# A change to a kernel

A Trainium2 kernel in raw Bass. Each change is traced through the code before it is run; then its result is given, and at the end why.

## The inputs

From the reference program:

~~~python
D_MODEL = 1024
BATCH = 1
SEQ = 256
DEPTH = 2
GRID_W = 64
N_MIXERS = 2
NA_HEADS = 16
NA_HEAD_DIM = D_MODEL // NA_HEADS
NA_KH = 8
NA_KW = 16
DA_HEADS = 8
DA_HEAD_DIM = D_MODEL // (2 * DA_HEADS)
Q_BLOCK = 128
T5_BUCKETS = 32
T5_MAX_DIST = 128
D_FF = 2816
CONV_WIDTH = 3
PLE_DIM = 256
N_NORMS = 5
N_A_LAYERS = (DEPTH + 1) // 2
N_B_LAYERS = DEPTH // 2
EPS = 1e-6
DEPTH_2 = 1
HG_HEADS = 4
HG_KDIM = 128
HG_VDIM = 128
HG_FDIM = HG_HEADS * HG_KDIM
HG_WIDTH = HG_HEADS * HG_VDIM
CHUNK = 64
MLA_HEADS = 4
Q_LORA = 256
KV_LORA = 128
NOPE_DIM = 128
ROPE_DIM = 64
V_DIM = 128
QK_DIM = NOPE_DIM + ROPE_DIM
MLA_WIDTH = MLA_HEADS * V_DIM
QBLOCK = 128
ROPE_THETA = 10000.0
MIX_WIDTH = HG_WIDTH + MLA_WIDTH
IN_SIZES = (HG_FDIM, HG_FDIM, HG_WIDTH, HG_WIDTH, Q_LORA, KV_LORA, ROPE_DIM)
IN_WIDTH = sum(IN_SIZES)
_drawn_inputs = setup_inputs
def setup_inputs(seed=0):
    out = dict(first_inputs(seed))
    for name, value in second_inputs(seed + 1).items():
        if name != "x":
            out[name + "_2"] = value
    return out
def setup_inputs(seed=0):
    import zlib
    import numpy as np
    out = dict(_drawn_inputs(seed))
    spreads = {}
    factors = {'ffn_conv_b': 3.507,
     'ln_ffn1_2': 8.0,
     'ln_mix_2': 6.291,
     'hg_out_norm_2': 26.36,
     'q_a_norm_2': 8.0,
     'kv_a_norm_2': 24.4,
     'ln_ffn2_2': 27.742,
     'ln_ple_2': 64.0,
     'ln_final_2': 8.238,
     'p_2': 3.441,
     'w_ple_gate_2': 5.162,
     'w_ple_proj_2': 3.444}
    for name, (base, spread) in spreads.items():
        noise = np.random.default_rng([zlib.crc32(name.encode()), seed]).standard_normal(out[name].shape)
        drawn = base * np.exp(spread * noise) if base else spread * noise
        out[name] = __import__('jax').numpy.asarray(drawn.astype(out[name].dtype))
    for name, factor in factors.items():
        out[name] = (out[name] * factor).astype(out[name].dtype)
    return out
~~~

## The kernel

This version passes the check below. Parts that the changes do not touch are left out, as marked.

~~~python
from contextlib import ExitStack
import math
import numpy as np
import concourse.bass as bass
from concourse import mybir
ALU = mybir.AluOpType
ACT = mybir.ActivationFunctionType
F32 = mybir.dt.float32
F32R = mybir.dt.float32r
I32 = mybir.dt.int32
AX = mybir.AxisListType
P = 128
S = 256
T = S // P
D = 1024
KT = D // P
BANK = 512
F = 2816
FT = F // P
FB = 256
STEPS = F // FB
EPS = 1e-6
# ... lines 23 to 27 left out
NA_HEADS, NA_DIM = 16, 64
# ... lines 29 to 35 left out
QK = NOPE + ROPE
# ... lines 37 to 43 left out
def plan(w):
# ... lines 45 to 47 left out
    B = {}
    count = {"g": 0, "h": 0, "used": 0, "down": 0, "acc": 0, "x": 0}
    ev = []
    E = {}
    cols = [0, 0]
    X = {}
    ACC = {}
    def stage(name, groups, parts=0):
        G[name] = count["g"]
        count["g"] += groups
        count["h"] += parts
        H[name] = count["h"]
    def add(src, k, n, key):
        if key == "used":
            count["used"] += 1
            key = ("used", count["used"])
        slabs.append((src, k, n, key))
    def t_slab(mat, c0, g):
        add(mat[:, c0:c0 + 256].rearrange("(k p) n -> p k n", p=P), KT, 256, ("bank", g))
    def n_slab(mat, kh, c0, n, key):
        add(mat[kh * 512:(kh + 1) * 512, c0:c0 + n].rearrange("(k p) n -> p k n", p=P), 4, n, key)
    def acc_slabs(mat, ph):
        a = ACC[ph] = count["acc"]
        count["acc"] += 4
        if PHASES[ph] == "mix":
            for i, key in enumerate(("used", "used", ("acc", a + 3), ("acc", a + 4))):
                n_slab(mat, 1 - i // 2, (i % 2) * 512, 512, key)
        else:
            for i, key in enumerate(("used", ("acc", a + 3), "used", ("acc", a + 4))):
                n_slab(mat, i % 2, (i // 2) * 512, 512, key)
    def norm_stage(ph, t):
        if PHASES[ph] != "ple":
# ... lines 80 to 95 stand in the diff
            stage(f"pp{ph}", 4)
        norm_stage(ph, 0)
        if ph == 0:
            stage("vec", 1)
        B[ph] = len(slabs)
        if kind in ("na", "da"):
# ... lines 102 to 108 left out
            for half in range(2):
                n_slab(mat, 0, 2 * D + half * 512, 512, "used")
                n_slab(mat, 1, 2 * D + half * 512, 512, ("bank", G[f"v{ph}.1"] + half))
            stage(f"qk{ph}", 8)
            for i in range(8):
                t_slab(mat, i % 2 * D + 256 * (i // 2), G[f"qk{ph}"] + i)
            stage(f"att{ph}", 2 * (NA_HEADS if kind == "na" else DA_HEADS))
            if kind == "da":
                event(f"o{ph}", 2 * DA_HEADS - 4, 1.0 / 128, 2 * DA_HEADS - 4)
                event(f"last_o{ph}", 4, 1.0 / 128, 4)
# ... lines 119 to 121 left out
            B[f"wo{ph}"] = len(slabs)
            acc_slabs(wo, ph)
        elif kind in ("ffn", "glu"):
            norm_stage(ph, 1)
            stage(f"up{ph}", FT - 1)
# ... lines 127 to 129 left out
            if kind == "ffn":
                a, a0, b, b0, c = w["ffn_w_in"][layer], 0, w["ffn_w_in"][layer], F, w["ffn_w_out"][layer]
            elif ph == 6:
                a, a0, b, b0, c = w["w1_gate_2"][0], 0, w["w1_up_2"][0], 0, w["w1_down_2"][0]
            else:
                a, a0, b, b0, c = w["w2_gate_2"][0], 0, w["w2_up_2"][0], 0, w["w2_down_2"][0]
            B[f"down{ph}"] = count["down"]
# ... lines 137 to 143 stand in the diff
            pr = w["ple_w_proj"][layer] if ph < 6 else w["w_ple_proj_2"][0]
            ga = w["ple_w_gate"][layer] if ph < 6 else w["w_ple_gate_2"][0]
            norm_stage(ph, 1)
            add(pr.rearrange("(k p) n -> p k n", p=P), 2, D, ("bank", G[f"pp{ph}"] + 3))
            acc_slabs(ga, ph)
        else:
            win = w["w_in_2"][0]
            for t in range(T):
                event(f"cq{t}", 1, 1.0 / QLORA, 1)
                event(f"ckv{t}", 1, 1.0 / KVLORA, 1)
            for t in range(T):
                event(f"hg{t}", HG_HEADS, 1.0 / HG_DIM, HG_HEADS)
            stage("c0", 1)
# ... lines 157 to 164 left out
            add(w["w_q_up_2"][0].rearrange("(k p) n -> p k n", p=P), 2, MLA_HEADS * QK, ("bank", G["q"] + 3))
            stage("kn", 2)
            stage("vm", 2)
            add(w["w_kv_up_2"][0].rearrange("(k p) n -> p k n", p=P), 1, MLA_HEADS * (NOPE + VD),
# ... lines 169 to 171 left out
            B["hq"] = len(slabs)
# ... lines 173 to 185 left out
            stage("ho", 2)
            stage("om", 2, 2)
            B["wo7"] = len(slabs)
# ... lines 189 to 195 stand in the diff
    n_slabs = len(slabs)
    ctx = ExitStack()
    with ctx:
        def sb(name, shape, dt=F32):
            return ctx.enter_context(nc.sbuf_tensor(name, shape, dt))
        def sem(name):
            return ctx.enter_context(nc.semaphore(name))
        acc = ctx.enter_context(nc.psum_tensor("acc", [P, 4, BANK], F32))
        work = ctx.enter_context(nc.psum_tensor("work", [P, WORK, BANK], F32))
# ... lines 205 to 207 left out
        x = sb("x", [P, T, D])
        xn = sb("xn", [P, T, D])
        h32 = sb("h32", [P, 2, BANK])
# ... lines 211 to 214 left out
        gb = sb("gb", [P, D])
# ... lines 216 to 219 left out
        ssq = sb("ssq", [P, n_cols])
        ms = sb("ms", [P, n_cols])
        rstd = sb("rstd", [P, n_cols])
# ... lines 223 to 233 left out
        def z(a, b, shape=None, parts=P):
            v = Z[0:parts, a:b]
            if shape is None:
                return v
            names = "abcd"[:len(shape)]
            return v.rearrange(f"p ({' '.join(names)}) -> p {' '.join(names)}",
                               **{n: s for n, s in zip(names[1:], shape[1:])})
        qT, kT, vtok = z(0, 2048, (KT, S)), z(2048, 4096, (KT, S)), z(4096, 6144, (T, D))
        bias = z(6144, 9216, (8, 384))
        sc = z(9216, 12288, (6, BANK))
        pts = h32
        cbuf, glu, hid32 = z(0, 512, (2, S)), z(512, 1024, (2, S)), z(1024, 1536, (2, S))
        pp, prow = z(2048, 4096, (T, D)), z(4096, 4608, (T, 256))
# ... lines 247 to 256 left out
        lbr, lbt = z(10752, 11776, (2, HGW)), z(11776, 12288)
        U = sb("U", [P, P])
        vrow, crow = z(9216, 9344), z(9344, 9600, (2, P))
# ... lines 260 to 265 stand in the diff
        hi_done, lo_done = sem("hi_done"), sem("lo_done")
        used, down_done, acc_full = sem("slab_used"), sem("down_done"), sem("acc_full")
        gate_full, gate_ready = sem("gate_full"), sem("gate_ready")
        bank_full = [sem(f"bank_full{i}") for i in range(WORK)]
        bank_free = [sem(f"bank_free{i}") for i in range(WORK)]
        x_loaded = [sem(f"x_loaded{i}") for i in range(T)]
# ... lines 272 to 279 left out
        sq_done, rstd_done = sem("sq_done"), sem("rstd_done")
        xn_ready, x_ready = sem("xn_ready"), sem("x_ready")
# ... lines 282 to 290 left out
        out_ready, stored = sem("out_ready"), sem("stored")
        dve_chain, pool_chain = sem("dve_chain"), sem("pool_chain")
        sems = {"used": used, "down": down_done, "acc": acc_full, "gate": gate_full}
# ... lines 294 to 337 left out
        def tap_rows(eng):
            for l in range(2):
                eng.dma_start(crow[0:3 * FT, l, :], w["ffn_conv_w"][l].rearrange("k (f p) -> (k f) p", p=P))\
                    .then_inc(taps_loaded, 16)
                eng.dma_start(crow[3 * FT:4 * FT, l, :], w["ffn_conv_b"][l].rearrange("(f p) -> f p", p=P))\
# ... lines 343 to 345 left out
        def _(sp):
            for t in range(T):
                sp.dma_start(x[:, t, :], w["x"][0, t * P:(t + 1) * P, :]).then_inc(x_loaded[t], 16)
            for n, (src, k, c, _) in enumerate(slabs):
                if n == RAW:
                    tap_rows(sp)
                if n >= RAW:
                    sp.wait_ge(lo_done, n - RAW + 1)
# ... lines 354 to 362 stand in the diff
            def link(ins):
                links[0] += 1
                ins.then_inc(pool_chain, 1)
                pool.wait_ge(pool_chain, links[0])
            def select(view, fill, steps, last):
                for i, (base, pattern, mult, op) in enumerate(steps):
                    ins = pool.affine_select(out=view, in_=view, compare_op=op, fill=fill, base=base,
                                             pattern=pattern, channel_multiplier=mult)
                    if last is not None and i == len(steps) - 1:
                        ins.then_inc(last, 1)
                    else:
                        link(ins)
            names, raised = list(E), [0]
# ... lines 376 to 384 stand in the diff
            def load_na_bias(h):
                for half in range(2):
                    src = bass.AP(w["na_rpb"].tensor, h * RPB_H * RPB_W + (4 + half) * RPB_W + 15 - 63,
                                  [[1, 64], [RPB_W, 6], [1, 64]])
                    pool.dma_start(bias[half * 64:half * 64 + 64, h % 8, :].rearrange("p (s c) -> p s c", s=6), src)\
                        .then_inc(bias_dma, 16)
            def window(h0, n):
                for half in range(2):
                    v = bias[half * 64:half * 64 + 64, h0:h0 + n, :].rearrange("p h (s c) -> p (h s) c", s=6)
                    select(v[:, :, 0:48], NEG, [(-55, [[0, 6 * n], [1, 48]], 1, ALU.is_ge)], None)
                    select(v[:, :, 16:64], NEG, [(71 - 16, [[0, 6 * n], [-1, 48]], -1, ALU.is_gt)],
                           bias_ready if half else None)
            link(pool.memset(ident[:, :], 0.0))
            select(ident[:, :], 1.0, [(0, [[-1, P]], 1, ALU.not_equal)], ident_ready)
            link(pool.memset(mhalf[:, :], -0.5))
# ... lines 400 to 403 left out
            powers("pre0.1")
# ... lines 405 to 416 left out
            link(pool.memset(causal[:, :], 0.0))
            select(causal[:, :], NEG, [(2 * P - 1, [[-1, 384]], -1, ALU.is_ge)], bias_ready)
            link(pool.memset(U[:, :], 1.0))
            select(U[:, :].rearrange("p (c r) -> p c r", c=2), 0.0,
                   [(0, [[CHUNK, 2], [1, CHUNK]], -1, ALU.is_ge), (0, [[-CHUNK, 2], [0, CHUNK]], 1, ALU.is_ge)],
# ... lines 422 to 428 stand in the diff
                ins = pool.tensor_copy(ebr[:, 255 - hi + 1:255 - lo + 1], tT[:, b:b + 1].to_broadcast([8, hi - lo]))
                if b:
                    ins = pool.tensor_copy(ebr[:, 255 + lo:255 + hi], tT[:, 16 + b:17 + b].to_broadcast([8, hi - lo]))
            link(ins)
# ... lines 433 to 437 left out
            for ph in range(1, 10):
                powers(f"pre{ph}.1")
# ... lines 440 to 442 left out
                if ph == 7:
# ... lines 444 to 449 left out
                    link(pool.memset(lmask[:, :, :], 1))
# ... lines 451 to 477 left out
                    link(pool.tensor_tensor(dv[:, :, 3, :], bv[:, :, 3, :], over(last[:, :, 2], CHUNK), ALU.add))
# ... lines 479 to 482 left out
        def _(act):
# ... lines 484 to 493 left out
            def square_sum(junk, v, col):
                act.activation(junk, v, ACT.Square, accum_out=ssq[:, col:col + 1]).then_inc(sq_done, 1)
# ... lines 496 to 503 left out
            def tile_parts(ph, t):
                if ph < 10:
# ... lines 506 to 523 stand in the diff
                feed(b + 6)
                pre(ph + 1, 0)
                tile_parts(ph + 1, 0)
                finish(1)
                feed(b + 7)
                pre(ph + 1, 1)
# ... lines 530 to 535 left out
            def qkv(ph, first_exps):
                b = B[ph]
                for t in range(T):
                    feed(b + 4 + 2 * t)
                    for half in range(2):
                        g = G[f"v{ph}.{t}"] + half
                        evac(g, vtok[:, t, half * 512:(half + 1) * 512], bank(g))
                for i in range(8):
                    feed(b + i + 7)
                    g = G[f"qk{ph}"] + i
                    f = slice(i // 2 * 2, i // 2 * 2 + 2)
# ... lines 547 to 552 left out
            def attention(ph, base):
# ... lines 554 to 561 left out
                def head_squares(u):
                    g = g0 + 2 * u + 1
                    full(act, g)
                    for t in range(T):
                        square_sum(xn[:, t, u * P:(u + 1) * P], bank(g)[:, (1 - t) * P:(2 - t) * P], E["o3"][1] + 2 * u + t)
                    act.wait_ge(sq_done, EV[E["last_o3"][0]][2] - 2 * DA_HEADS + 2 * (u + 1))
                    for t in range(T):
                        ins = act.activation(xn[:, t, u * P:(u + 1) * P], bank(g)[:, (1 - t) * P:(2 - t) * P], ACT.Copy)
# ... lines 570 to 589 left out
                        head_squares(u - 1)
                    feed(base + min(u + 1, 3))
                if maps == 2:
                    head_squares(n - 1)
            def ffn(ph, kind):
                b, c0 = B[ph], B[f"down{ph}"]
                feed(b + 3)
                for c in range(FT):
                    j, g = c // 2, up_bank(ph, c)
                    if c == FT - 1 and ple_next(ph):
                        part_hi_of(G[f"pT{ph + 1}"], aux_hi[:, 2:4, :])
                    if c % 2 == 0:
                        feed(b + 3 * j + 3)
                    if kind == "ffn":
                        act.wait_ge(conv_done, c0 + c + 1)
                        act.activation(glu[:, c % 2, :], cbuf[:, c % 2, :], ACT.Gelu_apprx_tanh).then_inc(act_done, 1)
                    else:
                        full(act, g)
                        act.activation(glu[:, c % 2, :], bank(g)[:, 0:S], ACT.Silu).then_inc(act_done, 1)
                    if c % 2 == 0:
                        feed(b + 3 * j + 4)
                    if c >= 2:
                        act.wait_ge(down_done, c0 + c - 1)
                    evacuated(act, g)
                    act.activation(aux_hi[:, c % 2, :], hid32[:, c % 2, :], ACT.Copy).then_inc(hid_hi_done, 1)
                    if c % 2 == 0 and c < FT - 2:
                        feed(b + 3 * j + 5)
                nb = b + 3 * STEPS
                if ple_next(ph):
                    feed(nb + 2)
                    if kind == "ffn":
                        post(ph, 0)
                        post(ph, 1)
# ... lines 623 to 629 left out
                    for t in range(T):
                        pre(ph + 1, t)
                else:
                    for t in range(T):
                        pre(ph + 1, t)
# ... lines 635 to 637 left out
            def gains(src, n):
                act.dma_start(gb[:, 0:n], bass.AP(src.tensor, src.offset, [[0, P], [1, n]])).then_inc(gb_loaded, 16)
            def mixer(b):
# ... lines 641 to 672 left out
                for t in range(T):
# ... lines 674 to 676 left out
                    act.activation(kin[:, t, :], bank(g), ACT.Sigmoid, scale=-1.0).then_inc(bank_free[g % WORK], 1)
# ... lines 678 to 700 left out
                for t in range(T):
                    act.activation(gate[:, t, :], acc[:, t, :], ACT.Silu).then_inc(gate_ready, 1)
# ... lines 703 to 731 left out
            for ph, kind in enumerate(PHASES):
# ... lines 733 to 747 left out
                else:
                    def gates(t):
                        i, c = E[f"pre{ph}.{t}"]
                        act.wait_ge(rstd_done, i + 1)
                        for half in range(2):
                            act.wait_ge(acc_full, ACC[ph] + 2 * t + half + 1)
                            act.activation(xn[:, t, half * 512:(half + 1) * 512], acc[:, 2 * t + half, :],
                                           ACT.Sigmoid, scale=rstd[:, c:c + 1]).then_inc(sig_done, 1)
                    end_of_acc(ph, b + 1, gates)
        @block.vector
        def _(dve):
            links, fed, parts = [0], [0], [0]
            def link(ins):
                links[0] += 1
                ins.then_inc(dve_chain, 1)
                dve.wait_ge(dve_chain, links[0])
# ... lines 764 to 771 left out
            def turned(jobs, gain, flip=()):
# ... lines 773 to 779 left out
                for i, (g, hi, lo_) in enumerate(jobs):
# ... lines 781 to 790 left out
                    elif gain is None:
                        ins = dve.tensor_copy(dst, src)
                    elif gain == "subln":
                        ins = dve.tensor_scalar(dst, src, subg[:, 0:1], None, ALU.mult)
                    else:
                        c = gain + (4 * (i % 2) if k == 4 else 0)
                        ins = dve.tensor_tensor(dst.rearrange("p (a b) -> p a b", a=k),
                                                src.rearrange("p (a b) -> p a b", a=k),
                                                over(vecT[:, c:c + k], n // k), ALU.mult)
# ... lines 800 to 811 left out
            def normed(ph, t):
                if f"n{ph}.{t}" in X:
                    i, c = E[f"pre{ph}.{t}"]
                    dve.wait_ge(rstd_done, i + 1)
                    for q in range(2):
                        half = slice(q * 512, (q + 1) * 512)
                        dve.tensor_scalar(xn[:, t, half], x[:, t, half], rstd[:, c:c + 1], None, ALU.mult)\
                            .then_inc(xn_ready, 1)
# ... lines 820 to 834 stand in the diff
                feed(b + 6)
                normed(ph + 1, 0)
# ... lines 837 to 843 left out
            def attention(ph, base):
                g0, n, maps, u0 = G[ATT[ph]], N_UNITS[ph], MAPS[ph], units_before[ph]
                e0, vd, scale = exps_before(ph), (NA_DIM if ph == 0 else P), (QK ** -0.5 if ph == 7 else 0.125)
                def slots(u):
                    return (u % 4, u % 4 + 1) if maps == 1 else (2 * (u % 3), 2 * (u % 3) + 2)
                def scores(u):
# ... lines 850 to 856 left out
                    for s in range(a, b):
                        src = s if maps == 1 else 2 * (u % 2) + s - a
                        ins = dve.scalar_tensor_tensor(out=sc[:, s, :].rearrange("p (a b) -> p a b", a=2),
                                                       in0=acc[:, src, :].rearrange("p (a b) -> p a b", a=2),
                                                       scalar=scale, in1=window2(table), op0=ALU.mult, op1=ALU.add)
# ... lines 862 to 867 left out
                def weights(u):
# ... lines 869 to 877 left out
                    for a in range(2):
                        ins = dve.scalar_tensor_tensor(out=sc[:, s, a * S:(a + 1) * S],
                                                       in0=sc[:, s + 1, a * S:(a + 1) * S],
                                                       scalar=rinv[:, u % 4, 2 + a:3 + a],
                                                       in1=sc[:, s, a * S:(a + 1) * S], op0=ALU.mult, op1=ALU.add)
                    ins.then_inc(w_ready, 1)
                def output(u):
                    g = g0 + 2 * u + 1
                    dve.wait_ge(exp_done, e0 + 2 * (u + 1))
                    link(dve.reciprocal(rinv[:, u % 4, 0:2], rsum[:, u % 4, 0:2]))
                    full(dve, g)
                    col = u * vd + (HGW if ph == 7 else 0)
                    for a in range(2):
                        ins = dve.tensor_scalar(xn[:, 1 - a, col:col + vd], bank(g)[:, a * vd:(a + 1) * vd],
                                                rinv[:, u % 4, a:a + 1], None, ALU.mult)
# ... lines 893 to 901 left out
                else:
# ... lines 903 to 905 left out
                    for u in range(n):
                        if u + 1 < n:
                            weights(u + 1)
                        if u + 2 < n:
                            scores(u + 2)
                        feed(base + min(u + 1, 3))
            def ffn(ph, kind):
                b, c0 = B[ph], B[f"down{ph}"]
                layer = ph // 3
                feed(b + 3)
                for c in range(FT):
                    g, j = up_bank(ph, c), c // 2
                    if c == FT - 1 and ple_next(ph):
                        turned([(G[f"pT{ph + 1}"], aux_hi[:, 2:4, :], aux_lo[:, 2:4, :])], None)
                    full(dve, g)
                    if kind == "ffn":
                        src, dst = bank(g), cbuf[:, c % 2, :]
                        tap = [convT[:, layer, k * FT + c:k * FT + c + 1] for k in range(4)]
                        link(dve.tensor_scalar(dst, src[:, 0:S], tap[1], tap[3], ALU.mult, ALU.add))
                        link(dve.scalar_tensor_tensor(out=dst[:, 1:S], in0=src[:, 0:S - 1], scalar=tap[0],
                                                      in1=dst[:, 1:S], op0=ALU.mult, op1=ALU.add))
                        dve.scalar_tensor_tensor(out=dst[:, 0:S - 1], in0=src[:, 1:S], scalar=tap[2],
                                                 in1=dst[:, 0:S - 1], op0=ALU.mult, op1=ALU.add).then_inc(conv_done, 1)
                    if c % 2 == 0:
                        feed(b + 3 * j + 3)
                    dve.wait_ge(act_done, c0 + c + 1)
                    dve.tensor_tensor(hid32[:, c % 2, :], glu[:, c % 2, :], bank(g)[:, S:2 * S], ALU.mult)\
# ... lines 933 to 935 left out
                    dve.wait_ge(hid_hi_done, c0 + c + 1)
                    dve.tensor_tensor(aux_lo[:, c % 2, :], hid32[:, c % 2, :], aux_hi[:, c % 2, :].bitcast(F32),
                                      ALU.subtract).then_inc(hid_ready, 1)
                    if c % 2 == 0 and c < FT - 2:
                        feed(b + 3 * j + 5)
                nb = b + 3 * STEPS
                if ple_next(ph):
                    feed(nb + 2)
                for t in range(T):
# ... lines 945 to 954 stand in the diff
                feed(nb + 5 if ple_next(ph) else nb + 2)
                tile_parts(ph + 1, 1)
            def mixer(b):
                feed(b + 4)
                for t in range(T):
                    i, c = E[f"ckv{t}"]
                    dve.wait_ge(rstd_done, i + 1)
                    g, cq = G[f"c{t}"], E[f"cq{t}"][1]
                    dve.tensor_scalar(cn[:, t, 0:QLORA], bank(g)[:, 0:QLORA], rstd[:, cq:cq + 1], None, ALU.mult)
                    dve.tensor_scalar(cn[:, t, QLORA:384], bank(g)[:, QLORA:384], rstd[:, c:c + 1], None, ALU.mult)\
# ... lines 965 to 976 left out
                for i, (u, v) in enumerate(((x1, cos), (x2, sin), (x2, cos), (x1, sin))):
                    ins = dve.tensor_tensor(tmp[i], u, v, ALU.mult)
                link(ins)
                dve.tensor_tensor(x1, tmp[0], tmp[1], ALU.subtract)
                dve.tensor_tensor(x2, tmp[2], tmp[3], ALU.add).then_inc(rope_done, 1)
                attention(7, B["hq"] + 1)
                dve.wait_ge(lb_loaded, 16)
                link(dve.tensor_tensor(lbt, lbr[:, 0, :], lbr[:, 1, :], ALU.max))
# ... lines 985 to 993 left out
                for t in range(T):
# ... lines 995 to 999 left out
                    dve.tensor_tensor(kin[:, t, :], kin[:, t, :], lbr[:, 1, :], ALU.mult).then_inc(kin_ready, 1)
# ... lines 1001 to 1013 left out
                for i, m in enumerate(LEVELS[:-1]):
                    halves = dict(h=2, r=m)
# ... lines 1016 to 1019 left out
                    dve.tensor_tensor(o[:, :, 1, :], qv[:, :, 1, :], dv[:, :, 1, :], ALU.mult).then_inc(qk_ready, 1)
# ... lines 1021 to 1027 left out
                dve.tensor_tensor(o3[:, :, 0:P], hk[:, :, 0:P], d3[:, :, 0:P], ALU.mult).then_inc(qk_ready, 1)
# ... lines 1029 to 1033 left out
                for t in range(T):
                    i, c = E[f"hg{t}"]
                    dve.wait_ge(rstd_done, i + 1)
                    g, v = G["ho"] + t, xn[:, t, 0:HGW]
                    dve.tensor_tensor(v.rearrange("p (h c) -> p h c", h=4), bank(g, 4),
                                      over(rstd[:, c:c + 4], P), ALU.mult).then_inc(bank_free[g % WORK], 1)
                    evacuated(dve, g)
                    link(dve.tensor_tensor(v, v, gb[:, 0:HGW], ALU.mult))
                    dve.tensor_tensor(v, v, gate[:, t, :], ALU.mult).then_inc(xn_ready, 1)
# ... lines 1043 to 1051 left out
            def lambdas():
                dve.wait_ge(lam_loaded, 16)
                link(dve.tensor_tensor(lamp, lamr[:, :, 0, :], lamr[:, :, 1, :], ALU.mult))
                dve.tensor_reduce(lamc[:, 0:2], lamp, AX.X, ALU.add).then_inc(lam_sum, 1)
# ... lines 1056 to 1085 left out
            link(dve.tensor_tensor(lamc[:, 2:3], lame[:, 1:2], lame[:, 0:1], ALU.subtract))
# ... lines 1087 to 1091 left out
            for ph, kind in enumerate(PHASES):
                b = B[ph]
                if kind in ("na", "da"):
# ... lines 1095 to 1097 left out
                    attention(ph, B[f"wo{ph}"])
                    if kind == "da":
                        c = E["o3"][1]
                        dve.wait_ge(rstd_done, E["last_o3"][0] + 1)
                        for u in (N_UNITS[ph] - 2, N_UNITS[ph] - 1):
                            evacuated(dve, G[ATT[ph]] + 2 * u + 1)
                        for t in range(T):
                            v = xn[:, t, :].rearrange("p (h c) -> p h c", h=8)
                            dve.tensor_tensor(v, v, over(rstd[:, c + t:c + 2 * DA_HEADS:2], P), ALU.mult)\
# ... lines 1107 to 1112 left out
                    end_of_acc(ph, B[f"wo{ph}"], lambda t: post(ph, t))
                elif kind in ("ffn", "glu"):
                    ffn(ph, kind)
# ... lines 1116 to 1124 stand in the diff
                        for half in range(2):
# ... lines 1126 to 1140 stand in the diff
                pe.matmul(dst, stationary[0], moving[0], start=first, stop=False)
                pe.matmul(dst, stationary[0], moving[1], start=False, stop=False)
                return pe.matmul(dst, stationary[1], moving[0], start=False, stop=last)
# ... lines 1144 to 1150 left out
            every = slice(None)
            def cols(i, n=P):
                return slice(i * n, (i + 1) * n)
# ... lines 1154 to 1159 left out
            def columns(g, n):
                v, b = slab(n), open_bank(pe, g)
                for c in range(2):
                    for k in range(KT):
                        ins = product3(b[:, cols(c, S)], both(v, every, k, cols(c)), both(hT, every, k, every),
                                       k == 0, k == KT - 1)
                ins.then_inc(bank_full[g % WORK], 1)
            def turn_x(ph, t):
# ... lines 1168 to 1174 stand in the diff
                        pe.wait_ge(xn_ready, X[f"n{ph}.{t}"] - 1 + q)
                    g = G[f"n{ph}.{t}"] + q
                    b = open_bank(pe, g)
                    for i in range(4):
                        ins = pe.transpose(b[:, cols(i)], v[:, t, cols(4 * q + i)], ident[:, :])
                    ins.then_inc(bank_full[g % WORK], 1)
            def row_tile(banks, n, width, t, last, turn_at, ph):
                for i, b in enumerate(banks):
                    for kh in range(2):
# ... lines 1184 to 1189 left out
                        for k in range(4):
                            ins = product3(d[:, 0:width], both(hT, every, 4 * kh + k, cols(t)), both(v, every, k, every),
# ... lines 1192 to 1194 left out
                        elif last:
# ... lines 1196 to 1225 left out
            def into_acc(ph, n, parts):
                for t in range(T):
                    for i in range(4):
                        half, kh = i // 2, i % 2
# ... lines 1230 to 1232 left out
                        if kh == 1:
                            ins.then_inc(acc_full, 1)
# ... lines 1235 to 1238 left out
            def attention(ph):
# ... lines 1240 to 1242 left out
                def scores(u):
# ... lines 1244 to 1246 left out
                    for m in range(maps):
                        for a in range(2):
# ... lines 1249 to 1253 left out
                            else:
                                f, half = (u // 2, u % 2) if ph == 0 else (u, m)
# ... lines 1256 to 1259 left out
                if ph < 7:
                    for i in range(8):
# ... lines 1262 to 1266 left out
                        columns(G[f"qk{ph}"] + i, B[ph] + 4 + i)
# ... lines 1268 to 1272 left out
                for u in range(n):
# ... lines 1274 to 1284 left out
                    for a in range(2):
                        for k in range(T):
                            ins = pe.matmul(b[:, a * vd:(a + 1) * vd], pts[:, u % 2, cols(2 * k + a)],
                                            v[:, k, u * vd:(u + 1) * vd], start=k == 0, stop=k == 1)
                    ins.then_inc(bank_full[(g + 1) % WORK], 1)
            def ffn(ph):
                b0, c0 = B[ph], B[f"down{ph}"]
                def up(c):
                    g, n = up_bank(ph, c), b0 + 3 * (c // 2)
                    b = open_bank(pe, g)
                    for i in range(2):
                        v = slab(n + i)
                        for k in range(KT):
                            if c == 0 and i == 0 and k % 4 == 0:
                                pe.wait_ge(part_ready, H[f"n{ph}.1"] - 1 + k // 4)
                            ins = product3(b[:, cols(i, S)], both(v, every, k, cols(c % 2)), both(hT, every, k, every),
# ... lines 1301 to 1304 left out
                def down(c):
                    v = slab(b0 + 3 * (c // 2) + 2)
                    pe.wait_ge(hid_ready, c0 + c + 1)
                    for t in range(T):
# ... lines 1309 to 1316 stand in the diff
                        pe.wait_ge(prow_loaded, 16 * (ph // 3 + 1))
                        turn(G[f"pT{ph + 1}"], [prow[:, t, cols(k)] for k in range(2) for t in range(T)])
                    up(c)
                    down(c - 1)
                down(FT - 1)
                if ple_next(ph):
                    pe.wait_ge(part_ready, H[f"pT{ph + 1}"])
                    v = slab(B[ph + 1])
                    for i in range(4):
                        g = G[f"pp{ph + 1}"] + i
                        b = open_bank(pe, g)
                        for k in range(2):
                            ins = product3(b, both(aux, every, 2 + k, cols(i // 2)), both(v, every, k, cols(i % 2, 512)),
# ... lines 1330 to 1335 left out
            def mixer(b):
                row_phase(7, lambda t: [G[f"c{t}"]], b, QLORA + KVLORA + ROPE)
                for t in range(T):
                    evacuated(pe, G[f"c{t}"])
                    turn(G["m"] + t, [cn[:, t, cols(i)] for i in range(3)])
                pe.wait_ge(part_ready, H["m"])
                v = slab(b + 2)
                for t in range(T):
                    for i, (c0, c1) in enumerate(((0, 512), (512, 768))):
# ... lines 1345 to 1359 left out
                for t in range(T):
                    g = G["vm"] + t
                    d = open_bank(pe, g).rearrange("p (h c) -> p h c", h=MLA_HEADS)
                    product3(d, both(aux, every, 2, cols(t)), vv, True, True).then_inc(bank_full[g % WORK], 1)
# ... lines 1364 to 1444 left out
                for t in range(T):
                    pe.wait_ge(part_ready, H["om"] - 1 + t)
                    for half in range(2):
                        acc_piece(n + 2 + half, t, half, 0, False, True).then_inc(acc_full, 1)
# ... lines 1449 to 1494 left out
~~~

## The check

Each version is built for the chip and then run in the instruction-level simulator with its race detector on. The run must end, and the outputs must be finite and agree with the reference within bounds. A version can fail by a data race, a semaphore race, a deadlock, NaN or inf, wrong values, a read of memory that it has not written, or a refusal by the build. The simulator fills memory that was never written with NaN and refuses most reads of bytes that still belong to an earlier tile.

## Change 1, to the kernel above

~~~diff
--- before.py
+++ after.py
@@ -80,16 +80,16 @@
             count["x"] += 2
             X[f"n{ph}.{t}"] = count["x"]
         stage(f"n{ph}.{t}", 2, 2)
-    def event(name, n, scale, squares):
+    def event(name, n, scale, squares, halves=False):
         E[name] = (len(ev), cols[0])
-        cols[0] += n
+        cols[0] += 2 * n if halves else n
         cols[1] += squares
-        ev.append((n, scale, cols[1]))
+        ev.append((n, scale, cols[1], halves))
     def normalized(name):
         count["x"] += 1
         X[name] = count["x"]
     for t in range(T):
-        event(f"pre0.{t}", 1, 1.0 / D, 1)
+        event(f"pre0.{t}", 1, 1.0 / D, 2, True)
     for ph, kind in enumerate(PHASES):
         layer = ph // 3 if ph < 6 else 0
         if kind == "ple":
@@ -137,7 +137,7 @@
             for j in range(STEPS):
                 add(a[:, a0 + j * FB:a0 + (j + 1) * FB].rearrange("(k p) n -> p k n", p=P), KT, FB, "used")
                 t_slab(b, b0 + j * FB, G[f"up{ph}"] + 2 * j + 1 if j < STEPS - 1 else G[f"last_up{ph}"])
-                count["down"] += 2
+                count["down"] += 2 if j < STEPS - 1 else 4
                 add(c[j * FB:(j + 1) * FB, :].rearrange("(k p) n -> p k n", p=P), 2, D,
                     ("down", count["down"]))
         elif kind == "ple":
@@ -189,7 +189,7 @@
             acc_slabs(w["w_out_2"][0], ph)
         for name in {"na": ("post0", "pre0", "post1", "pre1"), "da": ("post0", "pre0", "post1", "pre1"),
                      "ffn": ("post0", "post1", "pre0", "pre1")}.get(kind, ("pre0", "pre1")):
-            event(f"{name[:-1]}{ph if name[:4] == 'post' else ph + 1}.{name[-1]}", 1, 1.0 / D, 1)
+            event(f"{name[:-1]}{ph if name[:4] == 'post' else ph + 1}.{name[-1]}", 1, 1.0 / D, 2, True)
     return slabs, G, H, B, ev, E, X, ACC, cols[0]
 def two_blocks(nc, w, out):
     slabs, G, H, B, EV, E, X, ACC, n_cols = plan(w)
@@ -260,6 +260,7 @@
         lamr, lamp = z(9600, 9856, (2, 2, 64)), z(9856, 9984, (2, 64))
         invf, ang, rot, turns = z(9984, 10016), z(10016, 10144, (2, T, 32)), z(10144, 10272), z(10272, 10400)
         ebr = z(9216, 9728, None, 8)
+        junk = z(10240, 12288, (4, BANK))
         tT = sb("tT", [8, 32])
         eb_dram = nc.dram_tensor("eb", (8, 512), F32, kind="Internal").ap()
         landed = [sem(f"landed{i}") for i in range(RAW)]
@@ -354,9 +355,11 @@
                 sp.dma_start(raw[:, n % RAW, 0:k * c].rearrange("p (k n) -> p k n", k=k), src)\
                     .then_inc(landed[n % RAW], 16)
             for t in range(T):
-                sp.wait_ge(out_ready, t + 1)
-                sp.dma_start(out[0, t * P:(t + 1) * P, :], xn[:, t, :]).then_inc(stored, 16)
-            sp.wait_ge(stored, 16 * T)
+                for q in range(2):
+                    half = slice(q * 512, (q + 1) * 512)
+                    sp.wait_ge(out_ready, 2 * t + q + 1)
+                    sp.dma_start(out[0, t * P:(t + 1) * P, half], xn[:, t, half]).then_inc(stored, 16)
+            sp.wait_ge(stored, 16 * 2 * T)
         @block.gpsimd
         def _(pool):
             links = [0]
@@ -376,9 +379,16 @@
             def powers(name):
                 while raised[0] <= names.index(name):
                     i, c = E[names[raised[0]]]
-                    n, scale, squares = EV[i]
-                    pool.wait_ge(sq_done, squares)
-                    link(pool.tensor_scalar(ms[:, c:c + n], ssq[:, c:c + n], scale, EPS, ALU.mult, ALU.add))
+                    n, scale, squares, halves = EV[i]
+                    if halves:
+                        pool.wait_ge(sq_done, squares - 1)
+                        link(pool.tensor_scalar(ms[:, c + 1:c + 2], ssq[:, c:c + 1], scale, EPS, ALU.mult, ALU.add))
+                        pool.wait_ge(sq_done, squares)
+                        link(pool.tensor_scalar(ms[:, c:c + 1], ssq[:, c + 1:c + 2], scale, ms[:, c + 1:c + 2],
+                                                ALU.mult, ALU.add))
+                    else:
+                        pool.wait_ge(sq_done, squares)
+                        link(pool.tensor_scalar(ms[:, c:c + n], ssq[:, c:c + n], scale, EPS, ALU.mult, ALU.add))
                     pool.tensor_tensor(rstd[:, c:c + n], ms[:, c:c + n], mhalf[:, 0:n], ALU.pow)\
                         .then_inc(rstd_done, 1)
                     raised[0] += 1
@@ -422,7 +432,7 @@
                    bias_ready)
             powers("pre1.1")
             pool.wait_ge(t5_loaded, 16)
-            pool.wait_ge(x_ready, 2)
+            pool.wait_ge(x_ready, 4)
             link(pool.memset(ebr, 0.0))
             for b in range(16):
                 lo, hi = BUCKET_LO[b], BUCKET_LO[b + 1]
@@ -506,18 +516,20 @@
                     for q in range(2):
                         hT_part(G[f"n{ph}.{t}"] + q, t, q)
             def pre(ph, t):
-                if ph == 0:
-                    act.wait_ge(x_loaded[t], 16)
-                else:
-                    act.wait_ge(x_ready, 2 * (ph - 1) + t + 1)
-                square_sum(xn[:, t, :], x[:, t, :], E[f"pre{ph}.{t}"][1])
+                for q in range(2):
+                    if ph:
+                        act.wait_ge(x_ready, 4 * (ph - 1) + 2 * t + q + 1)
+                    elif q == 0:
+                        act.wait_ge(x_loaded[t], 16)
+                    half = slice(q * 512, (q + 1) * 512)
+                    square_sum(xn[:, t, half], x[:, t, half], E[f"pre{ph}.{t}"][1] + q)
             def post(ph, t):
-                if ph in ACC:
-                    act.wait_ge(acc_full, ACC[ph] + 2 * t + 2)
-                else:
-                    act.wait_ge(down_done, B[f"down{ph}"] + FT - 1 + t)
-                square_sum(xn[:, t, :].rearrange("p (a b) -> p a b", a=2), acc[:, 2 * t:2 * t + 2, :],
-                           E[f"post{ph}.{t}"][1])
+                for q in range(2):
+                    if ph in ACC:
+                        act.wait_ge(acc_full, ACC[ph] + 2 * t + q + 1)
+                    else:
+                        act.wait_ge(down_done, B[f"down{ph}"] + FT - 1 + 2 * t + q)
+                    square_sum(junk[:, 2 * t + q, :], acc[:, 2 * t + q, :], E[f"post{ph}.{t}"][1] + q)
             def end_of_acc(ph, b, finish):
                 feed(b + 5)
                 finish(0)
@@ -820,15 +832,18 @@
             def post(ph, t):
                 i, c = E[f"post{ph}.{t}"]
                 i_gain = {0: 0, 1: 1, 3: 2, 4: 3}[ph]
-                dve.wait_ge(rstd_done, i + 1)
                 if t == 0:
                     dve.wait_ge(gb_loaded, 16 * (i_gain + 1))
-                halves = "p (a b) -> p a b"
-                link(dve.scalar_tensor_tensor(out=xn[:, t, :].rearrange(halves, a=2), in0=acc[:, 2 * t:2 * t + 2, :],
-                                              scalar=rstd[:, c:c + 1],
-                                              in1=gb[:, :].rearrange(halves, a=2),
-                                              op0=ALU.mult, op1=ALU.mult))
-                dve.tensor_tensor(x[:, t, :], x[:, t, :], xn[:, t, :], ALU.add).then_inc(x_ready, 1)
+                for q in range(2):
+                    dve.wait_ge(sq_done, EV[i][2] - 1 + q)
+                    half = slice(q * 512, (q + 1) * 512)
+                    ins = dve.tensor_tensor(xn[:, t, half], acc[:, 2 * t + q, :], gb[:, half], ALU.mult)
+                link(ins)
+                dve.wait_ge(rstd_done, i + 1)
+                for q in range(2):
+                    half = slice(q * 512, (q + 1) * 512)
+                    dve.scalar_tensor_tensor(out=x[:, t, half], in0=xn[:, t, half], scalar=rstd[:, c:c + 1],
+                                             in1=x[:, t, half], op0=ALU.mult, op1=ALU.add).then_inc(x_ready, 1)
             def end_of_acc(ph, b, finish):
                 feed(b + 5)
                 finish(0)
@@ -945,10 +960,11 @@
                     if kind == "ffn":
                         post(ph, t)
                     else:
-                        dve.wait_ge(down_done, c0 + FT - 1 + t)
-                        xv = x[:, t, :].rearrange("p (a b) -> p a b", a=2)
-                        dve.scalar_tensor_tensor(out=xv, in0=acc[:, 2 * t:2 * t + 2, :], scalar=0.5, in1=xv,
-                                                 op0=ALU.mult, op1=ALU.add).then_inc(x_ready, 1)
+                        for q in range(2):
+                            dve.wait_ge(down_done, c0 + FT - 1 + 2 * t + q)
+                            xv = x[:, t, q * 512:(q + 1) * 512]
+                            dve.scalar_tensor_tensor(out=xv, in0=acc[:, 2 * t + q, :], scalar=0.5, in1=xv,
+                                                     op0=ALU.mult, op1=ALU.add).then_inc(x_ready, 1)
                 for t in range(T):
                     normed(ph + 1, t)
                 tile_parts(ph + 1, 0)
@@ -1116,9 +1132,10 @@
                 elif kind == "mix":
                     mixer(b)
                     def add(t):
-                        dve.wait_ge(acc_full, ACC[7] + 2 * t + 2)
-                        xv = x[:, t, :].rearrange("p (a b) -> p a b", a=2)
-                        dve.tensor_tensor(xv, acc[:, 2 * t:2 * t + 2, :], xv, ALU.add).then_inc(x_ready, 1)
+                        for q in range(2):
+                            dve.wait_ge(acc_full, ACC[7] + 2 * t + q + 1)
+                            xv = x[:, t, q * 512:(q + 1) * 512]
+                            dve.tensor_tensor(xv, acc[:, 2 * t + q, :], xv, ALU.add).then_inc(x_ready, 1)
                     end_of_acc(ph, B["wo7"], add)
                 else:
                     def add_gated(t):
@@ -1126,15 +1143,16 @@
                             c = slice(half * 512, (half + 1) * 512)
                             dve.wait_ge(sig_done, 4 * (ph // 3 - (ph == 9)) + 2 * t + half + 1)
                             link(dve.tensor_tensor(xn[:, t, c], xn[:, t, c], pp[:, t, c], ALU.mult))
-                            ins = dve.tensor_tensor(x[:, t, c], x[:, t, c], xn[:, t, c], ALU.add)
-                        ins.then_inc(x_ready, 1)
+                            dve.tensor_tensor(x[:, t, c], x[:, t, c], xn[:, t, c], ALU.add).then_inc(x_ready, 1)
                     end_of_acc(ph, b + 1, add_gated)
             for t in range(T):
                 i, c = E[f"pre10.{t}"]
                 dve.wait_ge(rstd_done, i + 1)
                 dve.wait_ge(gb_loaded, 16 * 6)
-                dve.scalar_tensor_tensor(out=xn[:, t, :], in0=x[:, t, :], scalar=rstd[:, c:c + 1], in1=gb[:, :],
-                                         op0=ALU.mult, op1=ALU.mult).then_inc(out_ready, 1)
+                for q in range(2):
+                    half = slice(q * 512, (q + 1) * 512)
+                    dve.scalar_tensor_tensor(out=xn[:, t, half], in0=x[:, t, half], scalar=rstd[:, c:c + 1],
+                                             in1=gb[:, half], op0=ALU.mult, op1=ALU.mult).then_inc(out_ready, 1)
         @block.tensor
         def _(pe):
             def product3(dst, stationary, moving, first, last):
@@ -1168,7 +1186,7 @@
                 if ph == 10:
                     return
                 if PHASES[ph] == "ple":
-                    pe.wait_ge(x_ready, 2 * (ph - 1) + t + 1)
+                    pe.wait_ge(x_ready, 4 * (ph - 1) + 2 * t + 2)
                 v = x if PHASES[ph] == "ple" else xn
                 for q in range(2):
                     if v is xn:
@@ -1309,8 +1327,8 @@
                         for half in range(2):
                             ins = product3(acc[:, 2 * t + half, :], both(aux, every, c % 2, cols(t)),
                                            both(v, every, c % 2, cols(half, 512)), c == 0, c == FT - 1)
-                        if c == FT - 1 or (c < FT - 2 and t == 1):
-                            ins.then_inc(down_done, 1)
+                            if c == FT - 1 or (c < FT - 2 and t == 1 and half == 1):
+                                ins.then_inc(down_done, 1)
                 up(0)
                 for c in range(1, FT):
                     if c == FT - 1 and ple_next(ph):
~~~

### Trace

1. The diff, in order.
- `event` gains `halves`: two columns per event, four-field `ev` tuples, `squares` of 2.
- `count["down"]` grows by 4 on the last step of an ffn/glu phase.
- The post/pre events become halved.
- `junk = z(10240, 12288)` is a new view.
- The store is split in halves: `out_ready` to 4, `stored` to 64.
- `powers` sums two ssq columns through ms.
- Pool's `x_ready` wait goes from 2 to 4.
- ACT `pre` and `post` square per half, and post writes `junk` instead of xn.
- DVE `post` multiplies acc by gb before rstd is ready, then updates x per half.
- The glu, mix and gated adds, and the final norm, go per half.
- PE `turn_x` waits `4 * (ph - 1) + 2 * t + 2`.
- PE `down` increments `down_done` per half on the last c.

2. Halved events. Pre0.0 has c=0, squares 2; pre0.1 has c=2, squares 4. ACT writes ssq columns 0,1 then 2,3. Pool waits 1 and forms ms[1]=ssq[0]·scale+EPS, then waits 2 and forms ms[0]=ssq[1]·scale+ms[1]. Both are linked, and EPS enters once. `rstd[:, c:c+1]` is then right. The tuple keeps squares at index 2, so `EV[E["last_o3"][0]][2]` still reads the count. For na/da the event order post0, pre0, post1, pre1 matches ACT's `finish(0)`, `pre(ph+1, 0)`, `finish(1)`, `pre(ph+1, 1)`. Closed.

3. x_ready. Each phase now gives 4: post 2 per tile, glu 2, mix 2, gated 2. For phase 1, t=0, q=0, ACT waits 1; for t=1, q=1, it waits 4. Pool's 4 means the end of phase 0, as 2 did. PE for ph=2, t=0 waits 4+0+2=6, both halves of tile 0 of phase 1. These counts agree.

4. Does `junk` destroy live data? Its columns 10240..12288 are sc slots 2..5. ACT writes it in phases 0, 1, 3 and 4, after `acc_full` or `down_done`. The wo matmuls follow every attention matmul on PE, and the Trainium skill's TensorE page says matmuls complete in program order. So sc is dead by then. `lbr` and `lbt` lie in the range too but serve phase 7. `rot` and `turns` overlap at 10240..10400; the lines that fill them are left out, and nothing printed shows them live across a post.

5. DVE `post` in phase 0, tile 0. It waits `sq_done` at squares-1 and then squares, so ACT's read of bank 2t+q is over before DVE reads that same bank. That satisfies the bank rule of the skill's PSUM page. It writes xn[0, half]; the PE transposes of that tile preceded the acc group that was awaited. `link(ins)` orders the products before x is updated. ACT's pre q=0 writes xn half 0 only after x_ready says that DVE's read of it has finished. No race.

6. Gated add, output and store. Each x half is raised after its own link on xn. ACT overwrites xn[t, half] after that raise. Final stores wait 1, 2, 3, 4, and `stored` reaches 4·16=64. This matches `16 * 2 * T`.

7. `down_done` inside one phase, FT=22. For c=0..19 there is one increment each at t=1, half=1, giving 20; c=20 gives none; c=21 gives four. The total is 24. The plan adds 10·2+4=24. The slab of step 9 has key 20, raised after c=19; the slab of step 10 has key 24. `post` waits c0+21+2t+q, that is c0+21 to c0+24, each naming its own bank. Within the semaphore this is consistent.

8. What else uses the base? `B[f"down{ph}"] = count["down"]`, and both ACT and DVE take `c0 = B[f"down{ph}"]`. With it they wait on other semaphores:
- ACT: `act.wait_ge(conv_done, c0 + c + 1)`
- DVE: `dve.wait_ge(act_done, c0 + c + 1)` and `dve.wait_ge(hid_hi_done, c0 + c + 1)`
- PE: `pe.wait_ge(hid_ready, c0 + c + 1)`

Each of those rises once per c, 22 per phase. In the kernel before the change the base also advanced 22 per phase. Do they still agree?

9. Phase 1: c0=0. c=0 needs conv_done 1 and act_done 1; c=11 needs 12; c=21 needs 22. All are met. At its end conv_done=act_done=hid_hi_done=hid_ready=22, while count["down"] is 24.

10. Phase 4, the second ffn: c0=24. At c=0 DVE runs its three convolution instructions and raises conv_done to 23. It then reaches `dve.wait_ge(act_done, 25)`. ACT at c=0 sits at `act.wait_ge(conv_done, 25)` before the Gelu that would raise act_done above 22. DVE must pass its wait to reach c=1 and raise conv_done to 24, and would need c=2 for 25. ACT waits for DVE and DVE waits for ACT.

11. Could unseen increments supply the missing two? Before the change, phase 4 waited conv_done at 23 for c=0 with 22 raised by phase 1. Two extra increments would have let ACT read cbuf before the convolution finished in the version that passed. The diff adds none, and no printed changed line separates the two bases. PE stalls as well: `down(0)` waits hid_ready 25 while 22 is all it has.

12. Anything earlier? Phases 0 to 3 use only the halved counts of steps 2 to 6 and the ffn with base 0, and these close. Pool's added tensor_scalar touches only SBUF, and DVE's new instructions take at most one PSUM input each. The forecast is a certain stall at the first block of the second ffn, phase 4, with ACT and DVE waiting on each other for ever.

Verdict before the run: it deadlocks (chance of passing: 2 in 100).

### Result

The version deadlocked.

~~~text
DeadlockException: Deadlock detected!
simulate(): machine quiescent with 43 timeline(s) still parked — deadlock:
  core 0 I-1690: parked on SemWait { wait: SyncWait { sync_type: semaphore, id: 148, ant_name: Some("conv_done"), wait_mode: sem_ge_imm, wait_value: Some(25), wait_reg: None }, receive_overhead_ns: 8 }
  core 0 I-208: parked on SemWait { wait: SyncWait { sync_type: semaphore, id: 104, ant_name: Some("lo_done"), wait_mode: sem_ge_imm, wait_value: Some(74), wait_reg: None }, receive_overhead_ns: 0 }
  core 0 I-3635: parked on SemWait { wait: SyncWait { sync_type: semaphore, id: 149, ant_name: Some("act_done"), wait_mode: sem_ge_imm, wait_value: Some(25), wait_reg: None }, receive_overhead_ns: 7 }
[cut]
~~~

## Trying a fix

Steps 8 to 10 found this fault: `count["down"]` now grows 24 per phase, so `conv_done` and `act_done` wait for 25 where 23 is due. A repair must supply a second base of 22 per phase for those two, `hid_hi_done` and `hid_ready`, leaving `down_done` its own.

~~~diff
--- before.py
+++ after.py
@@ -47,5 +47,5 @@
     H = {}
     B = {}
-    count = {"g": 0, "h": 0, "used": 0, "down": 0, "acc": 0, "x": 0}
+    count = {"g": 0, "h": 0, "used": 0, "down": 0, "hid": 0, "acc": 0, "x": 0}
     ev = []
     E = {}
@@ -135,4 +135,6 @@
                 a, a0, b, b0, c = w["w2_gate_2"][0], 0, w["w2_up_2"][0], 0, w["w2_down_2"][0]
             B[f"down{ph}"] = count["down"]
+            B[f"hid{ph}"] = count["hid"]
+            count["hid"] += FT
             for j in range(STEPS):
                 add(a[:, a0 + j * FB:a0 + (j + 1) * FB].rearrange("(k p) n -> p k n", p=P), KT, FB, "used")
@@ -614,5 +616,5 @@
                         feed(b + 3 * j + 3)
                     if kind == "ffn":
-                        act.wait_ge(conv_done, c0 + c + 1)
+                        act.wait_ge(conv_done, B[f"hid{ph}"] + c + 1)
                         act.activation(glu[:, c % 2, :], cbuf[:, c % 2, :], ACT.Gelu_apprx_tanh).then_inc(act_done, 1)
                     else:
@@ -944,10 +946,10 @@
                     if c % 2 == 0:
                         feed(b + 3 * j + 3)
-                    dve.wait_ge(act_done, c0 + c + 1)
+                    dve.wait_ge(act_done, B[f"hid{ph}"] + c + 1)
                     dve.tensor_tensor(hid32[:, c % 2, :], glu[:, c % 2, :], bank(g)[:, S:2 * S], ALU.mult)\
                         .then_inc(bank_free[g % WORK], 1)
                     if c % 2 == 0:
                         feed(b + 3 * j + 4)
-                    dve.wait_ge(hid_hi_done, c0 + c + 1)
+                    dve.wait_ge(hid_hi_done, B[f"hid{ph}"] + c + 1)
                     dve.tensor_tensor(aux_lo[:, c % 2, :], hid32[:, c % 2, :], aux_hi[:, c % 2, :].bitcast(F32),
                                       ALU.subtract).then_inc(hid_ready, 1)
@@ -1323,5 +1325,5 @@
                 def down(c):
                     v = slab(b0 + 3 * (c // 2) + 2)
-                    pe.wait_ge(hid_ready, c0 + c + 1)
+                    pe.wait_ge(hid_ready, B[f"hid{ph}"] + c + 1)
                     for t in range(T):
                         for half in range(2):
~~~

Phase 4 then waits for 23 at c=0 on all four semaphores, which is what 22 plus one increment gives, while `down_done` keeps base 24 for the slab keys, the buffer reuse and the four last banks. The later glu phases get 44 and 66. No memory is added. The remaining risk is a left-out wait that uses the old base for one of the four, or a race on `junk` that the stall hid. Both look unlikely. Chance of passing: 86 in 100.

The patched version passed the check.

The run confirms that the first waits of phase 4 now match their semaphores, and that no further fault showed in this check; the patched version was not run on a chip. The patch cures the fault, adds no ordering and gives up nothing of the change. For `conv_done` the shared base of 22 per phase holds because its two phases, 1 and 4, come first: the glu phases do not raise it.

## Why change 1 failed

The rule comes from the code: a wait's base must equal what its own semaphore has gained by then. Before the change one base could serve all five semaphores, because `down_done` too gained 22 per phase. Nothing but that equality protected these lines. A chip would hang too: the Trainium skill, in Debugging Trainium Hangs, lists unsatisfiable semaphore waits as a cause of kernel hangs.

The trace in hindsight. The trace's forecast was right, and steps 8 to 10 decided it: one base served semaphores with different totals, 24 against 22.

Step 8 says "Each of those rises once per c, 22 per phase". `conv_done` is raised only under `if kind == "ffn":`, so it gains 22 in phases 1 and 4 and 0 in the glu phases 6 and 8. The stall in phase 4 is untouched by this.

Step 4 rested partly on left-out lines for `rot` and `turns`. The patched version keeps `junk` and passed, which settles that doubt for this check. Step 11 inferred the absence of hidden increments from the kernel that passed before the change; the parked waits bear that out.

To carry over. When a change raises one semaphore more often per phase and enlarges the shared counter behind it, list every wait that takes its base from that counter. Recompute the first wait of every later phase that uses the base, for each semaphore, against that semaphore's own increments.
